# Scratch buffer that holds the S5 gate's sigmoid between ScalarE and VectorE

A Trainium2 kernel in raw Bass, reviewed for correctness before it was run.

## The reference

~~~python
import math
import jax, jax.numpy as jnp
from jax import lax
import numpy as np
D_MODEL = 1024
BATCH = 1
SEQ = 256
DEPTH = 2
DEC_BATCH = 8
DEC_SEQ = 1
PAST_LEN = 256
PAGE_SIZE = 128
S5_WIDTH = D_MODEL // 4
S5_GROUP = 16
S5_GROUPS = S5_WIDTH // S5_GROUP
S5_STATE = 64
SB_HEADS = 4
SB_HEAD_DIM = 64
SB_WIDTH = SB_HEADS * SB_HEAD_DIM
SB_BLOCK = 128
SB_BIAS_INIT = -7.0
RET_WIDTH = D_MODEL - S5_WIDTH - SB_WIDTH
RET_HEADS = 4
RET_DV = RET_WIDTH // RET_HEADS
RET_DK = RET_DV // 2
RET_QK = RET_HEADS * RET_DK
RET_CHUNK = 128
ROPE_BASE = 10000.0
D_FF = 2816
CONV_W = 3
LN_EPS = 1e-5
RMS_EPS = 1e-6
ALPHA = (2.0 * DEPTH) ** 0.25
BETA = (8.0 * DEPTH) ** -0.25
SPLITS = [S5_WIDTH, SB_WIDTH, SB_WIDTH, SB_WIDTH, RET_QK, RET_QK, RET_WIDTH, RET_WIDTH]
D_IN = sum(SPLITS)
kernel_name = "hybrid_s5_stickbreak_retention_convffn_step"
F32 = jnp.float32
def layer_norm(x, g, b):
    xf = x.astype(F32)
    mu = jnp.mean(xf, -1, keepdims=True)
    var = jnp.mean(jnp.square(xf - mu), -1, keepdims=True)
    return ((xf - mu) * lax.rsqrt(var + LN_EPS) * g + b).astype(x.dtype)
def rms_norm(x, g):
    xf = x.astype(F32)
    return (xf * lax.rsqrt(jnp.mean(xf * xf, -1, keepdims=True) + RMS_EPS) * g).astype(x.dtype)
def s5_discretize(lam_re, lam_im, log_step, b_re, b_im):
    lam_re = jnp.minimum(lam_re.astype(F32), -1e-4)
    lam_im = lam_im.astype(F32)
    dt = jnp.exp(log_step.astype(F32))[:, None]
    ldt_re, ldt_im = lam_re * dt, lam_im * dt
    mag = jnp.exp(ldt_re)
    a_re, a_im = mag * jnp.cos(ldt_im), mag * jnp.sin(ldt_im)
    den = lam_re * lam_re + lam_im * lam_im
    n_re, n_im = a_re - 1.0, a_im
    f_re = (n_re * lam_re + n_im * lam_im) / den
    f_im = (n_im * lam_re - n_re * lam_im) / den
    b_re, b_im = b_re.astype(F32), b_im.astype(F32)
    bb_re = f_re[..., None] * b_re - f_im[..., None] * b_im
    bb_im = f_re[..., None] * b_im + f_im[..., None] * b_re
    return ldt_re, ldt_im, a_re, a_im, bb_re, bb_im
def s5_combine(e1, e2):
    a1r, a1i, b1r, b1i = e1
    a2r, a2i, b2r, b2i = e2
    return (a2r * a1r - a2i * a1i, a2r * a1i + a2i * a1r,
            a2r * b1r - a2i * b1i + b2r, a2r * b1i + a2i * b1r + b2i)
def s5_branch(u, x0_re, x0_im, lam_re, lam_im, log_step, b_re, b_im, c_re, c_im, d, w_glu):
    bn, L, _ = u.shape
    uf = u.astype(F32)
    ug = uf.reshape(bn, L, S5_GROUPS, S5_GROUP)
    ldt_re, ldt_im, a_re, a_im, bb_re, bb_im = s5_discretize(lam_re, lam_im, log_step, b_re, b_im)
    bu_re = jnp.einsum('blgh,gph->blgp', ug, bb_re)
    bu_im = jnp.einsum('blgh,gph->blgp', ug, bb_im)
    ar = jnp.broadcast_to(a_re, bu_re.shape)
    ai = jnp.broadcast_to(a_im, bu_re.shape)
    _, _, xr, xi = lax.associative_scan(s5_combine, (ar, ai, bu_re, bu_im), axis=1)
    steps = jnp.arange(1, L + 1, dtype=F32)[:, None, None]
    pm = jnp.exp(ldt_re * steps)
    pr, pi = pm * jnp.cos(ldt_im * steps), pm * jnp.sin(ldt_im * steps)
    x0r, x0i = x0_re.astype(F32)[:, None], x0_im.astype(F32)[:, None]
    xr = xr + pr * x0r - pi * x0i
    xi = xi + pr * x0i + pi * x0r
    y = (jnp.einsum('blgp,ghp->blgh', xr, c_re.astype(F32))
         - jnp.einsum('blgp,ghp->blgh', xi, c_im.astype(F32)))
    y = y.reshape(bn, L, S5_WIDTH) + d * uf
    h = jax.nn.gelu(y)
    out = h * jax.nn.sigmoid(h @ w_glu)
    return out, xr[:, -1], xi[:, -1]
def stick_breaking(q, k, v, bias, q_pos, k_pos):
    z = (jnp.einsum('bqhd,bkhd->bhqk', q, k).astype(F32) * (SB_HEAD_DIM ** -0.5)
         + bias.astype(F32)[None, :, None, None])
    valid = k_pos[None, :] < q_pos[:, None]
    log_beta = jax.nn.log_sigmoid(z)
    log_rest = jnp.where(valid, log_beta - z, 0.0)
    tail = lax.cumsum(log_rest, axis=3, reverse=True) - log_rest
    w = jnp.where(valid, jnp.exp(log_beta + tail), 0.0)
    return jnp.einsum('bhqk,bkhd->bqhd', w, v.astype(F32))
def sb_prompt(q, k, v, bias):
    L = q.shape[1]
    pos = jnp.arange(L)
    outs = [stick_breaking(q[:, lo:lo + SB_BLOCK], k[:, :lo + SB_BLOCK], v[:, :lo + SB_BLOCK], bias,
                           pos[lo:lo + SB_BLOCK], pos[:lo + SB_BLOCK])
            for lo in range(0, L, SB_BLOCK)]
    return jnp.concatenate(outs, axis=1)
def make_sb_sample(k_pool, v_pool, page_table):
    def attend(q, k, v, bias):
        bn, L = q.shape[:2]
        k_past = k_pool[page_table].reshape(bn, -1, SB_HEADS, SB_HEAD_DIM)
        v_past = v_pool[page_table].reshape(bn, -1, SB_HEADS, SB_HEAD_DIM)
        past = k_past.shape[1]
        k_all = jnp.concatenate([k_past.astype(k.dtype), k], axis=1)
        v_all = jnp.concatenate([v_past.astype(v.dtype), v], axis=1)
        return stick_breaking(q, k_all, v_all, bias, past + jnp.arange(L), jnp.arange(past + L))
    return attend
def rope(x, pos):
    half = RET_DK // 2
    inv = ROPE_BASE ** (-jnp.arange(half, dtype=F32) / half)
    ang = pos[:, None] * inv[None, :]
    cos, sin = jnp.cos(ang)[None, :, None, :], jnp.sin(ang)[None, :, None, :]
    x1, x2 = x[..., :half], x[..., half:]
    return jnp.concatenate([x1 * cos - x2 * sin, x1 * sin + x2 * cos], -1)
def ret_log_decay():
    return jnp.log1p(-jnp.exp2(-5.0 - jnp.arange(RET_HEADS, dtype=F32)))
def retention_chunk(s, q, k, v):
    L = q.shape[1]
    lg = ret_log_decay()
    idx = jnp.arange(L, dtype=F32)
    diff = idx[:, None] - idx[None, :]
    decay = jnp.where(diff >= 0, jnp.exp(lg[:, None, None] * jnp.maximum(diff, 0.0)), 0.0)
    inner = jnp.einsum('blhd,bmhd->bhlm', q, k) * decay
    o = jnp.einsum('bhlm,bmhe->blhe', inner, v)
    q_dec = q * jnp.exp(lg[None, :] * (idx[:, None] + 1.0))[None, :, :, None]
    o = o + jnp.einsum('blhd,bhde->blhe', q_dec, s)
    k_dec = k * jnp.exp(lg[None, :] * (L - 1.0 - idx[:, None]))[None, :, :, None]
    s = jnp.exp(lg * L)[None, :, None, None] * s + jnp.einsum('blhd,blhe->bhde', k_dec, v)
    return o, s
def retention_branch(q, k, v, g, pos, s0, gn_g, gn_b):
    bn, L = q.shape[:2]
    q = rope(q.astype(F32).reshape(bn, L, RET_HEADS, RET_DK), pos) * (RET_DK ** -0.5)
    k = rope(k.astype(F32).reshape(bn, L, RET_HEADS, RET_DK), pos)
    v = v.astype(F32).reshape(bn, L, RET_HEADS, RET_DV)
    chunk = RET_CHUNK if L % RET_CHUNK == 0 else L
    n = L // chunk
    def to_chunks(t):
        return t.reshape(bn, n, chunk, *t.shape[2:]).swapaxes(0, 1)
    def step(s, qkv):
        o, s = retention_chunk(s, *qkv)
        return s, o
    s_new, o = lax.scan(step, s0.astype(F32), (to_chunks(q), to_chunks(k), to_chunks(v)))
    o = o.swapaxes(0, 1).reshape(bn, L, RET_HEADS, RET_DV)
    mu = jnp.mean(o, -1, keepdims=True)
    var = jnp.mean(jnp.square(o - mu), -1, keepdims=True)
    o = ((o - mu) * lax.rsqrt(var + LN_EPS)).reshape(bn, L, RET_WIDTH) * gn_g + gn_b
    return jax.nn.silu(g) * o, s_new
def conv_ffn(x, prev, w_up, conv_w, conv_b, w_down):
    L = x.shape[1]
    h = x @ w_up
    hp = jnp.concatenate([prev.astype(h.dtype), h], axis=1)
    c = conv_b + sum(conv_w[j] * hp[:, j:j + L] for j in range(CONV_W))
    a, gate = jnp.split(c, 2, axis=-1)
    return (jax.nn.silu(gate) * a) @ w_down, hp[:, -(CONV_W - 1):]
def trunk_layer(x, pos, s5_re0, s5_im0, ret_s0, conv_prev, sb_attend, p):
    bn, L, _ = x.shape
    h = x @ p['w_in']
    u_a, q_b, k_b, v_b, q_c, k_c, v_c, g_c = jnp.split(h, list(np.cumsum(SPLITS)[:-1]), axis=-1)
    ya, s5r, s5i = s5_branch(u_a, s5_re0, s5_im0, p['lam_re'], p['lam_im'], p['log_step'],
                             p['b_re'], p['b_im'], p['c_re'], p['c_im'], p['d'], p['w_glu'])
    ya = rms_norm(ya, p['norm_a_g'])
    kb = k_b.reshape(bn, L, SB_HEADS, SB_HEAD_DIM)
    vb = v_b.reshape(bn, L, SB_HEADS, SB_HEAD_DIM)
    yb = sb_attend(q_b.reshape(bn, L, SB_HEADS, SB_HEAD_DIM), kb, vb, p['sb_bias']).reshape(bn, L, SB_WIDTH)
    yb = rms_norm(yb, p['norm_b_g'])
    yc, ret_s = retention_branch(q_c, k_c, v_c, g_c, pos, ret_s0, p['gn_g'], p['gn_b'])
    mix = jnp.concatenate([ya, yb, yc], axis=-1).astype(x.dtype) @ p['w_out']
    x = layer_norm(ALPHA * x + mix, p['ln1_g'], p['ln1_b'])
    f, conv_new = conv_ffn(x, conv_prev, p['w_up'], p['conv_w'], p['conv_b'], p['w_down'])
    x = layer_norm(ALPHA * x + f, p['ln2_g'], p['ln2_b'])
    return x, (kb, vb, s5r, s5i, ret_s, conv_new)
def setup_inputs(seed: int = 0) -> dict:
    key = jax.random.key(seed)
    ks = jax.random.split(key, 40)
    ctr = [0]
    def nxt():
        k = ks[ctr[0]]
        ctr[0] += 1
        return k
    def nrm(shape, scale):
        return scale * jax.random.normal(nxt(), shape, F32)
    n_pages = PAST_LEN // PAGE_SIZE
    n_used = DEC_BATCH * n_pages
    n_pool = n_used + (n_used + 3) // 4
    G, P = S5_GROUPS, S5_STATE
    inp = {}
    inp['x_prompt'] = nrm((BATCH, SEQ, D_MODEL), 1.0)
    inp['x_sample'] = nrm((DEC_BATCH, DEC_SEQ, D_MODEL), 1.0)
    inp['cache_k'] = nrm((DEPTH, n_pool, PAGE_SIZE, SB_HEADS, SB_HEAD_DIM), 1.0)
    inp['cache_v'] = nrm((DEPTH, n_pool, PAGE_SIZE, SB_HEADS, SB_HEAD_DIM), 1.0)
    inp['state_s5_re'] = nrm((DEPTH, DEC_BATCH, G, P), 1.0)
    inp['state_s5_im'] = nrm((DEPTH, DEC_BATCH, G, P), 1.0)
    inp['state_ret'] = nrm((DEPTH, DEC_BATCH, RET_HEADS, RET_DK, RET_DV), 1.0)
    inp['state_conv'] = nrm((DEPTH, DEC_BATCH, CONV_W - 1, 2 * D_FF), 1.0)
    inp['page_table'] = jax.random.permutation(nxt(), n_pool)[:n_used].reshape(DEC_BATCH, n_pages).astype(jnp.int32)
    inp['ln_in_g'] = 1.0 + nrm((D_MODEL,), 0.01)
    inp['ln_in_b'] = nrm((D_MODEL,), 0.01)
    inp['w_in'] = nrm((DEPTH, D_MODEL, D_IN), D_MODEL ** -0.5)
    inp['s5_lambda_re'] = -0.5 + nrm((DEPTH, G, P), 0.01)
    inp['s5_lambda_im'] = math.pi * jnp.arange(P, dtype=F32) + nrm((DEPTH, G, P), 0.01)
    inp['s5_log_step'] = jax.random.uniform(nxt(), (DEPTH, G), F32, math.log(1e-3), math.log(1e-1))
    inp['s5_b_re'] = nrm((DEPTH, G, P, S5_GROUP), (2.0 * S5_GROUP) ** -0.5)
    inp['s5_b_im'] = nrm((DEPTH, G, P, S5_GROUP), (2.0 * S5_GROUP) ** -0.5)
    inp['s5_c_re'] = nrm((DEPTH, G, S5_GROUP, P), (2.0 * P) ** -0.5)
    inp['s5_c_im'] = nrm((DEPTH, G, S5_GROUP, P), (2.0 * P) ** -0.5)
    inp['s5_d'] = nrm((DEPTH, S5_WIDTH), 1.0)
    inp['s5_w_glu'] = nrm((DEPTH, S5_WIDTH, S5_WIDTH), S5_WIDTH ** -0.5)
    inp['norm_a_g'] = 1.0 + nrm((DEPTH, S5_WIDTH), 0.01)
    inp['norm_b_g'] = 1.0 + nrm((DEPTH, SB_WIDTH), 0.01)
    inp['sb_logit_bias'] = SB_BIAS_INIT + nrm((DEPTH, SB_HEADS), 0.1)
    inp['ret_gn_g'] = 1.0 + nrm((DEPTH, RET_WIDTH), 0.01)
    inp['ret_gn_b'] = nrm((DEPTH, RET_WIDTH), 0.01)
    inp['w_out'] = nrm((DEPTH, D_MODEL, D_MODEL), BETA * D_MODEL ** -0.5)
    inp['ln1_g'] = 1.0 + nrm((DEPTH, D_MODEL), 0.01)
    inp['ln1_b'] = nrm((DEPTH, D_MODEL), 0.01)
    inp['ffn_w_up'] = nrm((DEPTH, D_MODEL, 2 * D_FF), D_MODEL ** -0.5)
    inp['ffn_conv_w'] = nrm((DEPTH, CONV_W, 2 * D_FF), CONV_W ** -0.5)
    inp['ffn_conv_b'] = nrm((DEPTH, 2 * D_FF), 0.01)
    inp['ffn_w_down'] = nrm((DEPTH, D_FF, D_MODEL), BETA * D_FF ** -0.5)
    inp['ln2_g'] = 1.0 + nrm((DEPTH, D_MODEL), 0.01)
    inp['ln2_b'] = nrm((DEPTH, D_MODEL), 0.01)
    return inp
def reference(x_prompt, x_sample, cache_k, cache_v, state_s5_re, state_s5_im, state_ret, state_conv,
              page_table, ln_in_g, ln_in_b, w_in, s5_lambda_re, s5_lambda_im, s5_log_step,
              s5_b_re, s5_b_im, s5_c_re, s5_c_im, s5_d, s5_w_glu, norm_a_g, norm_b_g, sb_logit_bias,
              ret_gn_g, ret_gn_b, w_out, ln1_g, ln1_b, ffn_w_up, ffn_conv_w, ffn_conv_b,
              ffn_w_down, ln2_g, ln2_b):
    xp = layer_norm(x_prompt, ln_in_g, ln_in_b)
    xs = layer_norm(x_sample, ln_in_g, ln_in_b)
    bp = xp.shape[0]
    pos_p = jnp.arange(xp.shape[1], dtype=F32)
    pos_s = PAST_LEN + jnp.arange(xs.shape[1], dtype=F32)
    zero_s5 = jnp.zeros((bp, S5_GROUPS, S5_STATE), F32)
    zero_ret = jnp.zeros((bp, RET_HEADS, RET_DK, RET_DV), F32)
    zero_conv = jnp.zeros((bp, CONV_W - 1, 2 * D_FF), xp.dtype)
    out_p, out_s = [], []
    for l in range(DEPTH):
        p = dict(w_in=w_in[l], lam_re=s5_lambda_re[l], lam_im=s5_lambda_im[l], log_step=s5_log_step[l],
                 b_re=s5_b_re[l], b_im=s5_b_im[l], c_re=s5_c_re[l], c_im=s5_c_im[l], d=s5_d[l],
                 w_glu=s5_w_glu[l], norm_a_g=norm_a_g[l], norm_b_g=norm_b_g[l], sb_bias=sb_logit_bias[l],
                 gn_g=ret_gn_g[l], gn_b=ret_gn_b[l], w_out=w_out[l], ln1_g=ln1_g[l], ln1_b=ln1_b[l],
                 w_up=ffn_w_up[l], conv_w=ffn_conv_w[l], conv_b=ffn_conv_b[l], w_down=ffn_w_down[l],
                 ln2_g=ln2_g[l], ln2_b=ln2_b[l])
        xp, st_p = trunk_layer(xp, pos_p, zero_s5, zero_s5, zero_ret, zero_conv, sb_prompt, p)
        xs, st_s = trunk_layer(xs, pos_s, state_s5_re[l], state_s5_im[l], state_ret[l], state_conv[l],
                               make_sb_sample(cache_k[l], cache_v[l], page_table), p)
        out_p.append(st_p)
        out_s.append(st_s)
    stk = lambda outs, i: jnp.stack([o[i] for o in outs], axis=0)
    return (xp, xs,
            stk(out_p, 0), stk(out_p, 1), stk(out_s, 0), stk(out_s, 1),
            stk(out_p, 2), stk(out_p, 3), stk(out_s, 2), stk(out_s, 3),
            stk(out_p, 4), stk(out_s, 4),
            stk(out_p, 5), stk(out_s, 5))
_drawn_inputs = setup_inputs
def setup_inputs(seed=0):
    import zlib
    import numpy as np
    out = dict(_drawn_inputs(seed))
    spreads = {}
    factors = {'ln_in_g': 3.771,
     's5_lambda_re': 4.469,
     'norm_a_g': 8.0,
     'norm_b_g': 8.0,
     'ret_gn_g': 8.0,
     'ret_gn_b': 8.0,
     'ln1_g': 3.774,
     'ln1_b': 2.812,
     'ffn_conv_b': 8.0,
     'ln2_g': 3.832,
     'ln2_b': 3.185}
    for name, (base, spread) in spreads.items():
        noise = np.random.default_rng([zlib.crc32(name.encode()), seed]).standard_normal(out[name].shape)
        drawn = base * np.exp(spread * noise) if base else spread * noise
        out[name] = __import__('jax').numpy.asarray(drawn.astype(out[name].dtype))
    for name, factor in factors.items():
        out[name] = (out[name] * factor).astype(out[name].dtype)
    return out
~~~

## The kernel before

This version failed with a data race:

~~~text
RaceCondition: Single-core race (core 0)
READ(yb_90) without proper synchronization with prior op WRITE(yb_90) which is DVE instruction #177, but this READ is only synchronized with DVE instructions through #174.
Prior Instruction I-8242 : DVE TensorCopy wait:S[sby]>=1 out=[dt.float32@yb_90_set:[[528, 128], [1, 256]]] in=[dt.float32@ps_set+3072:[[4096, 128], [1, 256]]]  update:S[ybev]++1
Current Instruction I-8246 : DVE TensorTensor wait:S[sig]>=1 out=[dt.float32@yg_89_set:[[528, 128], [1, 528]]] in=[dt.float32@yg_89_set:[[528, 128], [1, 528]], dt.float32@yb_90_set:[[528, 128], [1, 528]]] op=AluOpType.mult  update:S[ya]++1
~~~

Parts that the change does not touch are left out, as marked.

~~~python
import math
from contextlib import ExitStack
import numpy as np
import concourse.bass as bass
from concourse import mybir
F32 = mybir.dt.float32
F32R = mybir.dt.float32r
ALU = mybir.AluOpType
ACT = mybir.ActivationFunctionType
P = 128
SEQ, NS = 256, 8
T = SEQ + NS
DEPTH, D_MODEL, D_FF = 2, 1024, 2816
KT = D_MODEL // P
FT = D_FF // P
HEADS, DH, DV = 4, 64, 128
PAGES, PAGE, POOL = 2, 128, 20
ALPHA = (2.0 * DEPTH) ** 0.25
LN_EPS, RMS_EPS = 1e-5, 1e-6
J = 8
HJ = J // 2
DEC = 384
U, QB_, KB, VB_, QC, KC, VC, GC = 0, 2, 4, 6, 8, 10, 12, 16
N_IN, N_OUT, N_UP = 20, KT, 2 * FT
N_DOWN = KT * FT // 8
UNITS = N_IN + N_OUT + N_UP + N_DOWN
RING = 5
PLAIN_UP = N_IN + N_OUT
SPLIT = [i for i in range(N_IN, UNITS) if i != PLAIN_UP]
SPLITS = len(SPLIT)
SRING = 4
POOL_FROM = [2, 0]
OUT_BANK = [3, 4, 6, 7]
CSLOTS = 8
S5_ACT = [5, 6, 8]
PHASES_AT = [11, 13, 15, 17]
TAB_AT = [(6, 8), (0, 3)]
AT = [{"b00": 2, "b01": 3, "ss": 5, "sc": 6, "vbt": 8, "b10": 11, "b11": 12, "c0": 13, "vt": 16, "tails": 17,
       "c1": 18, "glu": 19, "inner": 19, "kt": 19, "values": 19, "rsq": 19, "rt": 19, "out": 19, "sv": 19,
       "yt": 19, "gmean": 19, "gvar": 19, "rms": 19},
      {"b00": 2, "b01": 3, "ss": 5, "sc": 6, "b10": 7, "b11": 8, "c0": 8, "vbt": 9, "tails": 11, "c1": 13,
       "glu": 14, "inner": 15, "kt": 15, "vt": 15, "values": 15, "rsq": 15, "rt": 16, "out": 16, "sv": 16,
       "yt": 17, "gmean": 17, "gvar": 18, "rms": 18}]
PER = {"norm_a_g": 2, "norm_b_g": 2, "gn_g": 4, "gn_b": 4, "ln1_g": 8, "ln1_b": 8, "ln2_g": 8,
       "ln2_b": 8, "s5_d": 2, "cw0": N_UP, "cw1": N_UP, "cw2": N_UP, "cb": N_UP, "bias": HEADS, "biasr": 1}
COL, _at = {}, 2 * KT
for _n, _w in PER.items():
    COL[_n] = _at
    _at += _w
PER_LAYER = _at - 2 * KT
N_VEC = 2 * KT + DEPTH * PER_LAYER
CONSTS = ["mean_v", "mean_d", "ident", "tri", "ones", "mask", "mean_w"]
LOG_GAMMA = np.log1p(-np.exp2(-5.0 - np.arange(HEADS)))
TWO_PI = 2.0 * math.pi
TWO_PI_HI = float(np.float32(6.28125))
TWO_PI_LO = TWO_PI - TWO_PI_HI
PI_SAFE = 3.1415925
TWO_PI_IN = 6.283185
ROUND = 1.5 * 2.0**23
ROUND_15 = 1.5 * 2.0**8
def hybrid_step(nc, A, O):
    with ExitStack() as ctx:
        sems = {}
        def S(name):
            if name not in sems:
                sems[name] = ctx.enter_context(nc.semaphore(name))
            return sems[name]
        place = {}
        here = [-(-nc.sbuf_base // 64) * 64]
        def at(name, shape, over=None, dt=F32):
            size = int(np.prod(shape[1:])) * 4
            if over is None:
                place[name] = here[0]
                here[0] += -(-size // 32) * 32
            else:
                place[name] = place[over[0]] + 4 * over[1]
            return nc.alloc_sbuf_tensor_at(name, shape, dt, offset=place[name])
        hb = at("hb", [P, N_IN, T])
        work = at("work", [P, 6, HJ, T])
        hff_hi = at("hff_hi", [P, FT, T], over=("hb", 0), dt=F32R)
        hff_lo = at("hff_lo", [P, FT, T], over=("hb", FT * T), dt=F32R)
        kv = at("kv", [P, NS, PAGES, 256])
        ZT = at("ZT", [P, 2, 1600])
        Z, SPL = ZT[:, 0], ZT[:, 1]
        here[0] += 4 * (SRING * 8 * P - 3200)
        SR = at("SR", [P, NS, 2, DV])
        VBC = at("VBC", [P, NS, DV])
        qz = at("qz", [P, 4, 4 * 32])
        zsb = at("zsb", [P, 2 * P])
        ots = at("ots", [P, 2 * DV])
        here[0] += 4 * (2 * KT * T - 3 * NS * DV - 4 * 128 - 2 * P - 2 * DV)
        w_hi = at("w_hi", [P, SRING, 8, P], over=("kv", 0), dt=F32R)
        w_lo = at("w_lo", [P, SRING, 8, P], over=("ZT", 0), dt=F32R)
        cat_hi = at("cat_hi", [P, KT, T], over=("work", 0), dt=F32R)
        cat_lo = at("cat_lo", [P, KT, T], over=("work", KT * T), dt=F32R)
        x_hi = at("x_hi", [P, KT, T], over=("SR", 0), dt=F32R)
        x_lo = at("x_lo", [P, KT, T], over=("SR", KT * T), dt=F32R)
        BR, BI, P1, P2, P3, P4 = (work[:, i] for i in range(6))
        ring = at("ring", [P, RING, 8, P])
        x = at("x", [P, KT, T])
        z = at("z", [P, KT, T])
        turn = at("turn", [P, 2, HJ, T])
        rg = turn[:, 0]
        tabs = [(turn[:, 0, :, 0:SEQ], turn[:, 1, :, 0:SEQ]), (z[:, 0:HJ, 0:SEQ], z[:, HJ:J, 0:SEQ])]
        RI = at("RI", [P, HEADS, DEC])
        KD = at("KD", [P, 2, 256])
        VT = at("VT", [P, 2, HEADS * DV])
        VBt = at("VBt", [P, 2, 256])
        disc = at("disc", [P, 12, 264], over=("RI", 0))
        sqo = RI[:].rearrange("p a b -> p (a b)")[:, 0:HEADS * T].rearrange("p (a b) -> p a b", b=T)
        s5in = at("s5in", [P, 3, 264])
        s5b = at("s5b", [P, 2, 256])
        bb = at("bb", [P, 2, 256])
        s5c = at("s5c", [P, 2, J, 32])
        s5x0 = at("s5x0", [P, 2, J, NS])
        are, aim, mag, fhi, flo = (at(n, [P, J]) for n in ("are", "aim", "mag", "fhi", "flo"))
        stmp = at("stmp", [P, 4, HJ, NS])
        s5o = at("s5o", [P, 2, J, NS + 1])
        wglu = at("wglu", [P, 2, 256])
        yd = at("yd", [P, 2, T])
        yg = at("yg", [P, 2, T])
        yb = at("yb", [P, 2, T])
        sg = yb
        sq2 = at("sq2", [P, 2, T])
        rs2 = at("rs2", [P, T])
        lnr = at("lnr", [P, T])
        sqt = at("sqt", [P, 3, T])
        acc = at("acc", [P, 2, T])
        rms2 = at("rms2", [P, 2, T], over=("sqt", 0))
        ysb = at("ysb", [P, 2, 256], over=("sqt", 0))
        sqa = at("sqa", [P, 2, T], over=("acc", 0))
        eps_all, halfpi = at("eps_all", [P, 2]), at("halfpi", [P, 1])
        eps_t = {LN_EPS: eps_all[:, 0:1], RMS_EPS: eps_all[:, 1:2]}
        VS = at("VS", [NS, HEADS * DV])
        conv = at("conv", [P, CSLOTS, T], over=("yd", 0))
        Oh = at("Oh", [P, HEADS, T])
        RSO = at("RSO", [P, 2, DV])
        qsd = at("qsd", [P, 2, NS, HEADS])
        qkd = at("qkd", [P, 2, NS, HEADS])
        prev = at("prev", [P, N_UP, 2, NS])
        spre = at("spre", [P, N_UP, NS])
        cout = at("cout", [P, N_UP, 10])
        vec = at("vec", [P, N_VEC])
        cst = at("cst", [P, len(CONSTS), P])
        dtab = at("dtab", [P, HEADS, SEQ])
        rope = at("rope", [P, 2, T])
        steps = at("steps", [P, SEQ])
        kdec = at("kdec", [P, 2, HEADS])
        gam = at("gam", [P, 1])
        pidx = at("pidx", [1, NS * PAGES], dt=mybir.dt.int32)
        assert here[0] <= nc.sbuf_usable_end, (here[0], nc.sbuf_usable_end)
        C = {n: cst[:, i] for i, n in enumerate(CONSTS)}
        ps = ctx.enter_context(nc.psum_tensor("ps", [P, 8, 512], F32))
        vs_dram = [nc.dram_tensor(f"vs_scratch{l}", [NS, HEADS * DV], F32, kind="Internal").ap()
                   for l in range(DEPTH)]
        def pv(L, name, i=0, n=1):
            c = L * PER_LAYER + COL[name] + i
            return vec[:, c:c + n]
        PER_LN = {"lnc": 1, "lnd": KT, "lnsq": KT, "lnacc1": 1, "lnacc2": 1,  "lnmean": 1, "lnvar": 1, "lnmu2": 1,
                  "lnv": 1, "lnln": 1, "lnr": 1, "xn": KT, "x": KT}
        def needq(eng, name, q, k):
            eng.wait_ge(S(name), q * PER_LN[name] + k)
        class Engine:
            def __init__(self, eng, own):
                self.eng, self.own, self.n, self.last = eng, own, {}, None
            def did(self, ins, name=None):
                name = name or self.own
                ins.then_inc(S(name), 1)
                self.n[name] = self.n.get(name, 0) + 1
                self.last = (name, self.n[name])
            def settle(self):
                if self.last:
                    self.eng.wait_ge(S(self.last[0]), self.last[1])
        def need(eng, name, L, k):
            eng.wait_ge(S(name), L * PERL[name] + k)
        PERL = {"in_evac": N_IN, "z": 16, "bb": 1, "tph": 2, "tab": 4, "cneg": 1, "bu": 4, "buev": 4,
                "s5rd": 2, "s5x": 2, "s5y": 2, "yd": 2, "gelu": 1,
                "glu": 2, "sig": 1, "ya": 1, "sqa": 1, "rms": 2, "rmsl": 1, "rmsr": 1, "cata": 2,
                "qk": 1, "trk": 1, "kd": 1, "trv": 2, "vt": 2, "trvb": 1, "vbt": 1,
                "trvs": 1, "vs": 1, "rin": 4, "ri": 4, "rstate": 1, "rso": 1, "srg": 1, "sr": 1, "qs": 5,
                "rsq": 1, "otev": 1, "rot": 1, "osamp": 1, "ro": 4, "oev": 4, "gmean": 4, "gd": 4, "gsq": 4,
                "gvar": 4, "gv1": 1, "gr": 1, "gsil": 1,
                "catc": 4, "qz0": 1, "qb": 2, "sbz": 4, "zev": 4, "sbzs": 1, "zrow": 1, "zst": 1, "zs": 1,
                "spe": 1, "spl": 1, "sbs": 4, "zsub": 4, "sbss": 1, "zsubs": 1, "zmin": 1, "wexp": 1, "w": 1,
                "sby": 2, "ybev": 2, "sbys": 1, "ysev": 1, "yst": 1, "ybs": 1, "sqb": 1, "catb": 2,
                "cat_hi": KT, "cat_lo_pool": 4, "cat_lo_dve": 4, "up_free": N_UP, "fc": N_UP, "fs": FT, "prod": FT,
                "hff_hi": FT, "hff_lo": FT, "spre": 1,
                "x_hi_act": KT // 2, "x_hi_dve": KT // 2, "x_lo_dve": KT // 2, "x_lo_pool": KT // 2,
                "w_hi": SPLITS, "used": UNITS}
        def by_pool(i):
            return i in (N_IN, N_IN + 1, N_IN + 5, N_IN + 6, PLAIN_UP + 2) or (i >= N_IN + N_OUT + N_UP and i % 2 == 0)
        def wait_low(eng, L, i):
            mine = [u for u in SPLIT if by_pool(u) == by_pool(i)]
            eng.wait_ge(S("w_lo_pool" if by_pool(i) else "w_lo_dve"), L * len(mine) + mine.index(i) + 1)
        def split_slot(i):
            return SPLIT.index(i) % SRING
        cat = [hb[:, U], hb[:, U + 1], hb[:, QB_], hb[:, QB_ + 1]] + [hb[:, GC + h] for h in range(HEADS)]
        def ring_slot(n):
            return n % RING
        def sample_rows(bank, cols):
            return ps[:, bank, 0:cols].rearrange("p (k r) -> p k r", r=32)
        block = ctx.enter_context(nc.Block())
        @block.sync
        def _(sp):
            sp.dma_start(s5in[:], A["s5in"][0]).then_inc(S("ld_s5in"), 16)
            sp.dma_start(cst[:, 0:2], A["cst"][:, 0:2]).then_inc(S("ld_means"), 16)
            sp.dma_start(z[:], A["xT"]).then_inc(S("ld_x"), 16)
            sp.dma_start(cst[:, 2:], A["cst"][:, 2:]).then_inc(S("ld_cst"), 16)
            sp.dma_start(s5b[:], A["s5b"][0]).then_inc(S("ld_s5b"), 16)
            sp.dma_start(vec[:], A["vec"]).then_inc(S("ld_vec"), 16)
            sp.dma_start(steps[:], A["steps"]).then_inc(S("ld_steps"), 16)
            sp.dma_start(pidx[:], A["pages"]).then_inc(S("ld_pages"), 16)
            def layer_params(L):
                if L > 0:
                    need(sp, "s5y", L - 1, 2)
                    need(sp, "bb", L - 1, 1)
                    need(sp, "glu", L - 1, 2)
                    need(sp, "bu", L - 1, 16)
                    sp.wait_ge(S("dve_x0"), L * 2)
                    sp.dma_start(s5in[:], A["s5in"][L]).then_inc(S("ld_s5in"), 16)
                    sp.dma_start(s5b[:], A["s5b"][L]).then_inc(S("ld_s5b"), 16)
                sp.dma_start(s5c[:], A["s5c"][L]).then_inc(S("ld_s5c"), 16)
                sp.dma_start(s5x0[:], A["s5x0"][L]).then_inc(S("ld_x0"), 16)
                sp.dma_start(wglu[:], A["wglu"][L]).then_inc(S("ld_wglu"), 16)
            def unit(L, i):
                n = L * UNITS + i
                if n >= RING:
                    former = n - RING
                    if former % UNITS in SPLIT:
                        wait_low(sp, former // UNITS, former % UNITS)
                    else:
                        sp.wait_ge(S("used"), former + 1)
                sp.dma_start(ring[:, ring_slot(n)], A["units"][n]).then_inc(S(f"ld_w{ring_slot(n)}"), 16)
            def pages(L, what, part=0, parts=1):
                n = NS * PAGES // parts
                for s in range(part * n, (part + 1) * n):
                    idx = sp.value_load(pidx[0:1, s:s + 1], min_val=0, max_val=POOL - 1)
                    src = A[what][L][bass.ds(idx, 1)].rearrange("a p c -> p (a c)")
                    sp.dma_start(kv[:, s // PAGES, s % PAGES], src).then_inc(S("ld_kv"), 16)
            layer_params(0)
            for L in range(DEPTH):
                for i in range(4):
                    unit(L, i)
                if L == 0:
                    sp.dma_start(rope[:], A["rope"]).then_inc(S("ld_rope"), 16)
                    sp.dma_start(dtab[:], A["dtab"]).then_inc(S("ld_dtab"), 16)
                    sp.dma_start(kdec[:], A["kdec"]).then_inc(S("ld_kdec"), 16)
                    sp.dma_start(gam[:], A["gam"]).then_inc(S("ld_gam"), 16)
                    sp.wait_ge(S("ld_pages"), 16)
                else:
                    sp.wait_ge(S("used"), UNITS * L)
                    need(sp, "spre", L - 1, 1)
                    sp.wait_ge(S("st_prev"), 16 * L)
                for i in range(4, 13):
                    unit(L, i)
                    if i < 8:
                        pages(L, "kpool", i - 4, 4)
                    if i == 8:
                        sp.dma_start(SR[:], A["sret"][L]).then_inc(S("ld_sr"), 16)
                sp.dma_start(prev[:], A["prev"][L]).then_inc(S("ld_prev"), 16)
                need(sp, "sbzs", L, 1)
                pages(L, "vpool")
                for i in range(13, UNITS):
                    unit(L, i)
                    if i == N_IN + N_OUT + N_UP // 2 and L + 1 < DEPTH:
                        layer_params(L + 1)
            for t in (0, KT // 2):
                needq(sp, "x", 2 * DEPTH, t + KT // 2)
                sp.dma_start(O["y"][:, t:t + KT // 2], x[:, t:t + KT // 2]).then_inc(S("st_y"), 16)
            sp.wait_ge(S("st_y"), 32)
        @block.tensor
        def _(pe):
            E = Engine(pe, "pe_step")
            mm = nc.tensor.matmul
            holder = {}
            def claim(bank, reader, L, k):
                if bank in holder:
                    h = holder[bank]
                    (needq if h[0] in PER_LN else need)(pe, *h)
                holder[bank] = (reader, L, k)
                return ps[:, bank]
            def unit_ready(n):
                pe.wait_ge(S(f"ld_w{ring_slot(n)}"), 16 * (n // RING + 1))
            def tile8(L, i, out, rhs, ready=None):
                n = L * UNITS + i
                unit_ready(n)
                for k in range(8):
                    if ready:
                        ready(k)
                    ins = mm(out, ring[:, ring_slot(n), k], rhs(k), start=(k == 0), stop=(k == 7))
                E.did(ins, "used")
            def split_product(out, i, b, hi, lo, start, stop):
                wh, wl = w_hi[:, split_slot(i), b], w_lo[:, split_slot(i), b]
                mm(out, wh, hi, start=start, stop=False)
                mm(out, wh, lo, start=False, stop=False)
                return mm(out, wl, hi, start=False, stop=stop)
            def ln_shift(q):
                bank = claim(4, "lnd", q, KT)
                E.did(mm(bank[:, 0:T], C["mean_v"], z[:, 0], start=True, stop=True), "lnc")
            def ln_sums(q):
                b1, b2 = claim(5, "xn", q, KT), claim(6, "lnv", q, 1)
                first = POOL_FROM[q > 0]
                for t in range(first):
                    needq(pe, "lnsq", q, t + 1)
                    E.did(mm(b2[:, 0:T], C["mean_d"], sqt[:, t % 3], start=(t == 0), stop=False), "lnsq_pe")
                needq(pe, "lnacc1", q, 1)
                mm(b1[:, 0:T], C["mean_d"], acc[:, 0], start=True, stop=False)
                needq(pe, "lnacc2", q, 1)
                mm(b2[:, 0:T], C["mean_d"], acc[:, 1], start=(first == 0), stop=False)
                needq(pe, "lnd", q, KT)
                E.did(mm(b1[:, 0:T], C["mean_d"], z[:, KT - 1], start=False, stop=True), "lnmean")
                needq(pe, "lnsq", q, KT)
                E.did(mm(b2[:, 0:T], C["mean_d"], sqt[:, (KT - 1) % 3], start=False, stop=True), "lnvar")
            def s5_b(L, hf, c):
                if hf == 0 and c == 0:
                    need(pe, "bb", L, 1)
                need(pe, "in_evac", L, hf + 1)
                for jj in range(HJ):
                    bank = claim(4 + jj, "buev", L, 2 * hf + c + 1)
                    ins = mm(bank[:, 0:T], bb[32 * jj:32 * jj + 32, c, hf * P:(hf + 1) * P],
                             hb[32 * jj:32 * jj + 32, U + hf], start=True, stop=True)
                E.did(ins, "bu")
            def s5_c(L, hf):
                need(pe, "s5x", L, hf + 1)
                if hf == 0:
# ... lines 326 to 514 left out
            for L in range(DEPTH):
                at_ = AT[L]
                for i in range(N_IN):
# ... lines 518 to 564 left out
                    if i == at_["rms"]:
                        rms(L, sqa, "sqa", "rmsl", "rms", 2)
                        rms(L, sq2, "sqb", "rmsl", "rms", 3)
                outs = [claim(i, "z", L, i + 1)[:, 0:T] for i in range(3)]
                for k in range(KT):
# ... lines 570 to 630 left out
        def _(act):
            E = Engine(act, "act_step")
# ... lines 633 to 693 left out
            def s5_tables(L, hf):
                need(act, "tph", L, hf + 1)
                TC, TS = tabs[hf]
# ... lines 697 to 750 left out
            for L in range(DEPTH):
                at_ = AT[L]
                for i in range(N_IN):
# ... lines 754 to 803 left out
                    if i == at_["glu"]:
                        need(act, "glu", L, 2)
                        E.did(f(sg[:], ps[:, 2:4, 0:T], ACT.Sigmoid), "sig")
                    if L > 0 and i == at_["vt"]:
                        v_tokens(L)
# ... lines 809 to 823 left out
                    if i == at_["gmean"]:
                        logs()
                        need(act, "ybev", L, 2)
                        need(act, "ybs", L, 1)
                        E.did(f(sq2[:], yb[:], ACT.Square), "sqb")
                        for h in range(HEADS):
                            need(act, "gd", L, h + 1)
# ... lines 831 to 882 left out
        def _(dve):
            E = Engine(dve, "dve_step")
# ... lines 885 to 1020 left out
            def s5_pre(L, hf):
                TC, TS = tabs[hf]
# ... lines 1023 to 1054 left out
            def s5_post(L, hf):
                TC, TS = tabs[hf]
# ... lines 1057 to 1146 left out
            def sb_out(L):
                for ht in range(2):
                    need(dve, "sby", L, ht + 1)
                    E.did(cp(yb[:, ht, 0:SEQ], ps[:, 6 + ht, 0:SEQ]), "ybev")
            def sb_sample_out(L):
                need(dve, "yst", L, 1)
                turned = ps[:, 3].rearrange("p (b h g r) -> p h g b r", b=2, h=2, g=4)
                for ht in range(2):
                    for c in range(2):
                        r = slice(64 * c, 64 * c + 64)
                        E.did(cp(yb[r, ht, SEQ:T].rearrange("p (g b) -> p g b", b=2), turned[r, ht, :, :, 2 * ht + c]),
                              "ybs" if ht and c else None)
            def sb_cat(L):
                need(dve, "rmsr", L, 1)
                for t in range(2):
                    E.did(stt(hb[:, QB_ + t], yb[:, t], pv(L, "norm_b_g", t), rms2[:, 1], ALU.mult, ALU.mult), "catb")
            def gn_center(L):
                for h in range(HEADS):
# ... lines 1165 to 1180 left out
            def s5_out(L):
                need(dve, "sig", L, 1)
                E.did(tt(yg[:], yg[:], sg[:], ALU.mult), "ya")
            def s5_cat(L):
                need(dve, "rmsr", L, 1)
# ... lines 1186 to 1297 left out
        def _(pool):
            E = Engine(pool, "pool_step")
# ... lines 1300 to 1370 left out
def lay_out(i):
    f = np.float32
    D = DEPTH
# ... lines 1374 to 1429 left out
_OUTS = {"y": (P, KT, T), "kv": (DEPTH, P, 4, T), "s5": (DEPTH, P, 2, J, NS + 1), "rprompt": (DEPTH, P, 2, DV),
         "rsample": (DEPTH, P, NS, 2, DV), "conv": (DEPTH, P, N_UP, 10), "convprev": (DEPTH, P, N_UP, NS)}
def kernel(**inputs):
# ... lines 1433 to 1436 left out
    A = {k: nc.dram_tensor(f"in_{k}", v.shape, mybir.dt.from_np(v.dtype), kind="ExternalInput").ap()
         for k, v in arrays.items()}
    O = {k: nc.dram_tensor(f"out_{k}", s, F32, kind="ExternalOutput").ap() for k, s in _OUTS.items()}
# ... lines 1440 to 1442 left out
    D = DEPTH
# ... lines 1444 to 1456 left out
~~~

## The change

The S5 branch multiplies its gelu output `yg` by a sigmoid gate that ScalarE reads out of PSUM banks 2 and 3. That gate needs a [P, 2, T] scratch tile only for a short time, so it shares a buffer with another short-lived value instead of taking SBUF of its own. The change makes `sg` share `sq2`, which later holds the squares of the stick-breaking output, so that the gate no longer lies in the tile VectorE fills with that output. Layout, schedule and semaphores stay as they were.

~~~diff
--- before.py
+++ after.py
@@ -119,10 +119,10 @@
         wglu = at("wglu", [P, 2, 256])
         yd = at("yd", [P, 2, T])
         yg = at("yg", [P, 2, T])
         yb = at("yb", [P, 2, T])
-        sg = yb
         sq2 = at("sq2", [P, 2, T])
+        sg = sq2
         rs2 = at("rs2", [P, T])
         lnr = at("lnr", [P, T])
         sqt = at("sqt", [P, 3, T])
         acc = at("acc", [P, 2, T])
~~~

## The check

The check is the build for the chip, then a run in the instruction-level simulator with its race detector on. The run must end, and the outputs must be finite and agree with the reference within bounds. The ways it can end:

A. it passes
B. a data race: two accesses to the same memory (SBUF, PSUM or DRAM) that nothing orders, a PSUM bank conflict among them
C. a semaphore race: a wait that different increments can meet, or an increment or clear that is not ordered with a wait and can change what the wait sees
D. deadlock or hang: instructions wait on each other for ever, whether the build finds the cycle, the simulator stops, or the run times out
E. NaN or inf turns up in an output or on the way
F. wrong values: finite, but they differ from the reference by more than the check allows
G. a read of memory that was never written or still holds another tile's data, or an access out of bounds
H. the build refuses the kernel: no space, an operand or instruction that the hardware rules do not allow, or a check of the builder such as low-precision accumulation
I. the chip stops the program with an error

## The review, before the run

**What the old report establishes.** `sb_out` wrote `yb` as DVE #177 (`ybev`). `s5_out`, four instruction ids later, read `sg`, which was the same bytes. Both waits are for layer 0 (`sby>=1`, `sig>=1`). VectorE's order there is therefore `sb_out`, then `s5_out`. The gate had been overwritten before it was read, and no semaphore lay between the two VectorE instructions. With `sg = sq2`, `s5_out` reads `yg` and `sq2` and no longer touches `yb`, so this pair is gone.

**Accesses to `sq2` in the visible code.**
- ScalarE writes the gate: `f(sg[:], ps[:, 2:4, 0:T], ACT.Sigmoid)`, "sig".
- VectorE reads it in `s5_out`.
- ScalarE writes `f(sq2[:], yb[:], ACT.Square)`, "sqb".
- PE reads it in `rms(L, sq2, "sqb", ...)`.
- `conv` lies over `yd`, `yg`, `yb` and `sq2`. Each is 2·264·4 = 2112 bytes, a multiple of 32, so `sq2` is conv slots 6 and 7.

**Gate write to gate read.** `need(dve, "sig", L, 1)` orders it. Safe.

**Gate read to square write (least trusted).** ScalarE does not visibly wait for "ya" here. It waits `need(act, "ybev", L, 2)` and `need(act, "ybs", L, 1)`. "ybev" does not cover the read, because `sb_out` precedes `s5_out`. "ybs" does cover it if `sb_sample_out` follows `s5_out` on VectorE.

In layer 0 the ids leave no room for `sb_sample_out` between the two. It is also unlikely directly before `sb_out`. Its copies write `yb` too, and the detector named #177 while VectorE was synchronised only through #174. The sample path also needs `yst`, from the `sv` and `yt` steps that follow `values` and `out`.

Layer 1 has glu 14, values 15, yt 17 and gmean 17, which gives the same direction. A "ya" wait for `sqa` earlier on ScalarE may close it a second time, but that code is not shown.

**Sigmoid write to Square write.** Both are on ScalarE. The chain sig, `s5_out`, "ybs" orders them as well.

**Square to PE.** The `rms` call names "sqb". This is unchanged.

**Layer 1's gate against layer 0.** PE's layer-0 `rms` read precedes its layer-1 glu matmuls, and ScalarE waits `need(act, "glu", L, 2)`. With 44 up units over 8 slots, conv slots 6 and 7 are last used by units 38 and 39 if slots rotate in order. Their products feed the down projection, the layer norm, and then layer 1's input. The old location, slots 4 and 5, relied on the same chain.

**Layer 0's `conv` after the gate.** The gate read ends long before the first up unit. The later `rms` read of `sq2` already needed that ordering.

**`yb` now.** It holds only `sb_out` and `sb_sample_out` data. It is read by Square after both semaphores and by `sb_cat` after "rmsr". ScalarE no longer writes it.

**In-place `yg`.** "sig" follows "glu", so PE has finished reading `yg` before `s5_out` overwrites it.

**Counts, deadlock, build.** No increment, wait or bank claim changed. `sq2` is defined on the line before `sg`, shapes and dtype are identical, and the SBUF total is unchanged.

**Uninitialised reads and numerics.** The Sigmoid writes all of [P, 2, T] before the read. The arithmetic is unchanged, and the gate now reaches the multiply intact.

**Remaining risk.** The old run stopped in layer 0, so everything later is unproven by it. A user of `sq2` in the parts not shown, or a different VectorE order in layer 1, would appear as a race.

Chances: A 0.79, B 0.12, C 0.01, D 0.02, E 0.01, F 0.03, G 0.01, H 0.01, I 0.00.

Forecast: A

## The result

The version deadlocked.

~~~text
DeadlockException: Deadlock detected!
simulate(): machine quiescent with 53 timeline(s) still parked — deadlock:
  core 0 I-2853: parked on DeviceAcquire { device: Engine { engine: PE, component: WAIT_STAGE }, role: OTHER, parts: DeviceParts { mask: 65535, mode: 0 } }
  core 0 I-2853: parked on SemWait { wait: SyncWait { sync_type: semaphore, id: 126, ant_name: Some("w_lo_dve"), wait_mode: sem_ge_imm, wait_value: Some(26), wait_reg: None }, receive_overhead_ns: 29 }
  core 0 I-2854: parked on DeviceAcquire { device: Engine { engine: PE, component: WAIT_STAGE }, role: OTHER, parts: DeviceParts { mask: 65535, mode: 0 } }
  core 0 I-2855: parked on DeviceAcquire { device: Engine { engine: PE, component: WAIT_STAGE }, role: OTHER, parts: DeviceParts { mask: 65535, mode: 0 } }
  core 0 I-2856: parked on DeviceAcquire { device: Engine { engine: PE, component: WAIT_STAGE }, role: OTHER, parts: DeviceParts { mask: 65535, mode: 0 } }
  core 0 I-2857: parked on DeviceAcquire { device: Engine { engine: PE, component: WAIT_STAGE }, role: OTHER, parts: DeviceParts { mask: 65535, mode: 0 } }
  core 0 I-2858: parked on DeviceAcquire { device: Engine { engine: PE, component: WAIT_STAGE }, role: OTHER, parts: DeviceParts { mask: 65535, mode: 0 } }
  core 0 I-2859: parked on DeviceAcquire { device: Engine { engine: PE, component: WAIT_STAGE }, role: OTHER, parts: DeviceParts { mask: 65535, mode: 0 } }
  core 0 I-2860: parked on DeviceAcquire { device: Engine { engine: PE, component: WAIT_STAGE }, role: OTHER, parts: DeviceParts { mask: 65535, mode: 0 } }
  core 0 I-2870: parked on Device
~~~

## The repair

A later version passed the same check. Against the failing version:

~~~diff
--- before.py
+++ after.py
@@ -209,19 +209,19 @@
             sp.dma_start(s5b[:], A["s5b"][0]).then_inc(S("ld_s5b"), 16)
             sp.dma_start(vec[:], A["vec"]).then_inc(S("ld_vec"), 16)
             sp.dma_start(steps[:], A["steps"]).then_inc(S("ld_steps"), 16)
             sp.dma_start(pidx[:], A["pages"]).then_inc(S("ld_pages"), 16)
             def layer_params(L):
                 if L > 0:
                     need(sp, "s5y", L - 1, 2)
                     need(sp, "bb", L - 1, 1)
                     need(sp, "glu", L - 1, 2)
-                    need(sp, "bu", L - 1, 16)
+                    need(sp, "bu", L - 1, 4)
                     sp.wait_ge(S("dve_x0"), L * 2)
                     sp.dma_start(s5in[:], A["s5in"][L]).then_inc(S("ld_s5in"), 16)
                     sp.dma_start(s5b[:], A["s5b"][L]).then_inc(S("ld_s5b"), 16)
                 sp.dma_start(s5c[:], A["s5c"][L]).then_inc(S("ld_s5c"), 16)
                 sp.dma_start(s5x0[:], A["s5x0"][L]).then_inc(S("ld_x0"), 16)
                 sp.dma_start(wglu[:], A["wglu"][L]).then_inc(S("ld_wglu"), 16)
             def unit(L, i):
                 n = L * UNITS + i
                 if n >= RING:
~~~

## Why

**The fault.** `layer_params`, on SP, waits for a count that the kernel never produces:

- `need(sp, "bu", L - 1, 16)`, where `need` waits for `L * PERL[name] + k`, and `PERL` has `"bu": 4`.
- The line runs once, in `layer_params(1)`. The wait is therefore 0 · 4 + 16 = 16.

The only printed increment is in `s5_b`. There `E.did(ins, "bu")` stands after the `for jj in range(HJ)` loop, so each call counts one, for its last matmul. The call sites are not printed; the keys `b00`, `b01`, `b10`, `b11` of `AT` name four calls per layer, which agrees with `"bu": 4`. Layer 0 therefore ends with "bu" at 4, and both layers together would give 8. The number 16 is that of the matmuls in one layer (four calls of `HJ` = 4), not of the increments.

**Code order on SP.** In layer 0 the loop `for i in range(13, UNITS)` issues `unit(L, i)`. It then calls `layer_params(L + 1)` when `i == N_IN + N_OUT + N_UP // 2`, which is 20 + 8 + 22 = 50. SP issues unit 50, enters `layer_params(1)` and stops at the "bu" wait. The load of unit 51 comes later in SP's stream.

**The tool's message.** PE is parked on "w_lo_dve" ≥ 26. In `wait_low` the units that are not `by_pool` run 22, 23, 24, 27, 29, 31, 32, and so on. From 31 to 71, unit i in layer 0 waits for i − 25, so 26 is unit 51. Layer 1 starts at 58, because 57 such units belong to each layer. PE is thus waiting for the split of exactly the unit whose load stands behind SP's wait.

Layer 0's `s5_b` calls precede this on PE (`b11` is at 12) and have given their 4. Layer 1's four lie behind PE's parked wait, and even they would bring "bu" only to 8. The root is an unsatisfiable wait on SP; PE starves behind it.

**Why it shows only now.** The change from `sg = yb` to `sg = sq2` has no part in the deadlock. The earlier run stopped at the race in layer 0's gate multiply, before SP could issue unit 50: each load waits until the unit `RING` = 5 before it has been used or split, and the split weights have only `SRING` = 4 slots, so loads cannot run some 30 units ahead of their use. With the race gone, the run reached SP's bad wait.

**The repair.** Its single line, `need(sp, "bu", L - 1, 4)`, makes the wait 0 · 4 + 4 = 4, which is all of layer 0's `s5_b` calls. The later version passed with it. It is a cure: the wait still requires every layer-0 call to finish, and it can now be met. The waits on "s5y", "bb", "glu" and "dve_x0" are untouched and were satisfiable, since that version passes with them. It also keeps `sg = sq2`.

**Not settled.** The printed part of the message is cut off and shows no SP entry, so SP's position comes from the arithmetic. Whether the "bu" wait is needed at all is open: `s5_b` reads `bb` and `hb`, while the loads behind the wait in `layer_params` write `s5in`, `s5b`, `s5c`, `s5x0` and `wglu`. Dropping it is not run.

## On a chip

Yes, the kernel would hang on a chip: the semaphore can reach at most 8 and SP waits for 16, so the weight loads behind that wait never start. This rests on the code's counts and on the Trainium skill, "Debugging Trainium Hangs", which names an unsatisfiable semaphore wait as a cause of hangs that end in an execution timeout. It was not run on a chip.

## The review in hindsight

The sentence "No increment, wait or bank claim changed." is true; what went wrong is the conclusion drawn from it, which took unchanged waits for satisfiable waits. The review itself noted that "The old run stopped in layer 0, so everything later is unproven by it", yet it drew only the risk of another race from that, and gave deadlock 0.02.

The fault could be read in the printed code. Of the `need` lines in `layer_params`, "s5y" asks for 2 of 2, "bb" for 1 of 1 and "glu" for 2 of 2, but "bu" asks for 16 where `PERL` gives 4 per layer. `s5_b` increments once per call, outside the `jj` loop. Two layers give 8, so 16 cannot be reached.

The review did judge the changed line rightly. The place it trusted least, the gate read against the square write, raised no race, and the version that passed keeps `sg = sq2`.

## What to carry to other kernels

When a fix removes the first failure of a run, the code after that point is still untested, so check it as if it were new. For every semaphore wait, compare the value with the sum of the increments the kernel can issue by then (each DMA in this code adds 16), counting increments and not instructions: an increment placed after an inner loop counts once per call. In a deadlock report, turn the parked wait value back into its loop index and look at what the feeding queue does just before that index.
